# Layer-norm statistics on VectorE: the mean subtraction of the second half-columns is split from the scaling and issued earlier

A Trainium2 kernel in raw Bass, reviewed for correctness before it was run.

## The reference

~~~python
import math
import jax, jax.numpy as jnp
from jax import lax
import numpy as np
D_MODEL = 1024
BATCH = 1
SEQ = 512
DEPTH = 4
DEC_BATCH = 8
DEC_SEQ = 8
PAST_LEN = 1024
PAGE_SIZE = 128
N_MIXERS = 3
N_GMLP_LAYERS = (DEPTH + 2) // 3
N_CONV_LAYERS = (DEPTH + 1) // 3
N_MLA_LAYERS = DEPTH // 3
ALPHA = (2.0 * DEPTH) ** 0.25
BETA = (8.0 * DEPTH) ** -0.25
LN_EPS = 1e-5
RMS_EPS = 1e-6
GMLP_DIM = 2 * D_MODEL
GMLP_GROUPS = 8
GMLP_CHUNK = 128
CONV_WIDTH = 31
MLA_HEADS = 8
MLA_Q_RANK = 384
MLA_KV_RANK = 256
MLA_NOPE = 128
MLA_ROPE = 64
MLA_V = 128
ROPE_THETA = 10000.0
Q_BLOCK = 128
MLA_SCALE = (MLA_NOPE + MLA_ROPE) ** -0.5
FFN_DIM = ((8 * D_MODEL + 3 * 256 - 1) // (3 * 256)) * 256
kernel_name = 'hybrid_gmlp_conformer_mla_adaln_deepnorm_step'
def layer_norm(x, g, b):
    xf = x.astype(jnp.float32)
    mu = jnp.mean(xf, -1, keepdims=True)
    var = jnp.mean(jnp.square(xf - mu), -1, keepdims=True)
    return ((xf - mu) * lax.rsqrt(var + LN_EPS)).astype(x.dtype) * g + b
def rms_norm(x, g):
    xf = x.astype(jnp.float32)
    return (xf * lax.rsqrt(jnp.mean(jnp.square(xf), -1, keepdims=True) + RMS_EPS)).astype(x.dtype) * g
def rope(x, pos):
    half = x.shape[-1] // 2
    inv = ROPE_THETA ** (-jnp.arange(half, dtype=jnp.float32) / half)
    ang = pos.astype(jnp.float32)[:, None] * inv[None, :]
    cos = jnp.cos(ang)[None, :, None, :].astype(x.dtype)
    sin = jnp.sin(ang)[None, :, None, :].astype(x.dtype)
    x1, x2 = x[..., :half], x[..., half:]
    return jnp.concatenate([x1 * cos - x2 * sin, x2 * cos + x1 * sin], -1)
def adaln(c, w, b):
    m = (jax.nn.silu(c) @ w + b).reshape(c.shape[0], 6, 1, D_MODEL)
    return m[:, 0], m[:, 1], m[:, 2], m[:, 3], m[:, 4], m[:, 5]
def swiglu_ffn(h, wg, wu, wd):
    return (jax.nn.silu(h @ wg) * (h @ wu)) @ wd
def gmlp_mixer(h, w_in, ln_g, ln_b, w_s, b_s, w_out):
    bsz, t, _ = h.shape
    z = jax.nn.gelu(h @ w_in, approximate=False)
    u, v = z[..., :GMLP_DIM], z[..., GMLP_DIM:]
    v = layer_norm(v, ln_g, ln_b)
    l = min(t, GMLP_CHUNK)
    n = t // l
    cg = GMLP_DIM // GMLP_GROUPS
    causal = jnp.tril(jnp.ones((l, l), dtype=bool))
    w = jnp.where(causal[None], w_s[:, :l, :l], 0)
    vc = v.reshape(bsz, n, l, GMLP_GROUPS, cg)
    mixed = jnp.einsum('gts,bnsgc->bntgc', w, vc) + b_s[:, :l].T[None, None, :, :, None]
    y = (u * mixed.reshape(bsz, t, GMLP_DIM)) @ w_out
    return y, v
def conv_module(h, ctx, w_pw1, b_pw1, w_dw, b_dw, ln_g, ln_b, w_pw2, b_pw2):
    a = h @ w_pw1 + b_pw1
    a = a[..., :D_MODEL] * jax.nn.sigmoid(a[..., D_MODEL:])
    full = jnp.concatenate([ctx, a], 1)
    y = lax.conv_general_dilated(full, w_dw[:, None, :], window_strides=(1,), padding='VALID',
                                 dimension_numbers=('NWC', 'WIO', 'NWC'),
                                 feature_group_count=D_MODEL) + b_dw
    y = jax.nn.silu(layer_norm(y, ln_g, ln_b))
    return y @ w_pw2 + b_pw2, full[:, -(CONV_WIDTH - 1):]
def mla_project(h, pos, w_down, g_q, g_kv, w_uq, w_uk):
    bsz, t, _ = h.shape
    d = h @ w_down
    q_lat = rms_norm(d[..., :MLA_Q_RANK], g_q)
    ckv = rms_norm(d[..., MLA_Q_RANK:MLA_Q_RANK + MLA_KV_RANK], g_kv)
    kr = rope(d[..., MLA_Q_RANK + MLA_KV_RANK:][:, :, None, :], pos)[:, :, 0]
    q = (q_lat @ w_uq).reshape(bsz, t, MLA_HEADS, MLA_NOPE + MLA_ROPE)
    q_abs = jnp.einsum('bthn,chn->bthc', q[..., :MLA_NOPE], w_uk)
    q_rope = rope(q[..., MLA_NOPE:], pos)
    return q_abs, q_rope, ckv, kr
def mla_out(ctx, w_uv, w_o):
    bsz, t = ctx.shape[:2]
    o = jnp.einsum('bthc,chv->bthv', ctx, w_uv).reshape(bsz, t, MLA_HEADS * MLA_V)
    return o @ w_o
def mla_prompt_attend(q_abs, q_rope, ckv, kr):
    bsz, t = q_abs.shape[:2]
    nb = t // Q_BLOCK
    qa = q_abs.reshape(bsz, nb, Q_BLOCK, MLA_HEADS, MLA_KV_RANK).swapaxes(0, 1)
    qr = q_rope.reshape(bsz, nb, Q_BLOCK, MLA_HEADS, MLA_ROPE).swapaxes(0, 1)
    key_pos = jnp.arange(t)
    def block(args):
        qa_b, qr_b, start = args
        s = (jnp.einsum('bqhc,bkc->bhqk', qa_b, ckv)
             + jnp.einsum('bqhr,bkr->bhqk', qr_b, kr)).astype(jnp.float32) * MLA_SCALE
        q_pos = start + jnp.arange(Q_BLOCK)
        s = jnp.where(key_pos[None, :] <= q_pos[:, None], s, -jnp.inf)
        p = jax.nn.softmax(s, -1).astype(ckv.dtype)
        return jnp.einsum('bhqk,bkc->bqhc', p, ckv)
    ctx = lax.map(block, (qa, qr, jnp.arange(nb) * Q_BLOCK))
    return ctx.swapaxes(0, 1).reshape(bsz, t, MLA_HEADS, MLA_KV_RANK)
def mla_sample_attend(q_abs, q_rope, ckv_new, kr_new, ckv_past, kr_past):
    t = q_abs.shape[1]
    p_len = ckv_past.shape[1]
    s_past = (jnp.einsum('bqhc,bkc->bhqk', q_abs, ckv_past)
              + jnp.einsum('bqhr,bkr->bhqk', q_rope, kr_past)).astype(jnp.float32) * MLA_SCALE
    s_new = (jnp.einsum('bqhc,bkc->bhqk', q_abs, ckv_new)
             + jnp.einsum('bqhr,bkr->bhqk', q_rope, kr_new)).astype(jnp.float32) * MLA_SCALE
    s_new = jnp.where(jnp.tril(jnp.ones((t, t), dtype=bool)), s_new, -jnp.inf)
    p = jax.nn.softmax(jnp.concatenate([s_past, s_new], -1), -1).astype(ckv_new.dtype)
    return (jnp.einsum('bhqk,bkc->bqhc', p[..., :p_len], ckv_past)
            + jnp.einsum('bhqk,bkc->bqhc', p[..., p_len:], ckv_new))
def setup_inputs(seed: int = 0) -> dict:
    key = jax.random.key(seed)
    ks = iter(jax.random.split(key, 48))
    f32 = jnp.float32
    def nrm(shape, scale):
        return jax.random.normal(next(ks), shape, f32) * scale
    def gain(shape):
        return 1.0 + nrm(shape, 0.01)
    n_pages = PAST_LEN // PAGE_SIZE
    n_pool = (DEC_BATCH * n_pages * 5) // 4
    d = D_MODEL
    inputs = {}
    inputs['x_prompt'] = nrm((BATCH, SEQ, d), 1.0)
    inputs['x_sample'] = nrm((DEC_BATCH, DEC_SEQ, d), 1.0)
    inputs['cache_ckv'] = nrm((N_MLA_LAYERS, n_pool, PAGE_SIZE, MLA_KV_RANK), 1.0)
    inputs['cache_krope'] = nrm((N_MLA_LAYERS, n_pool, PAGE_SIZE, MLA_ROPE), 1.0)
    inputs['state_conv'] = nrm((N_CONV_LAYERS, DEC_BATCH, CONV_WIDTH - 1, d), 0.5)
    perm = jax.random.permutation(next(ks), n_pool)[:DEC_BATCH * n_pages]
    inputs['page_table'] = perm.reshape(DEC_BATCH, n_pages).astype(jnp.int32)
    inputs['c_prompt'] = nrm((BATCH, d), 1.0)
    inputs['c_sample'] = nrm((DEC_BATCH, d), 1.0)
    inputs['ada_w'] = nrm((DEPTH, d, 6 * d), d ** -0.5)
    inputs['ada_b'] = nrm((DEPTH, 6 * d), 0.01)
    inputs['ln_mix_g'] = gain((DEPTH, d))
    inputs['ln_mix_b'] = nrm((DEPTH, d), 0.01)
    inputs['ln_ffn_g'] = gain((DEPTH, d))
    inputs['ln_ffn_b'] = nrm((DEPTH, d), 0.01)
    inputs['ffn_w_gate'] = nrm((DEPTH, d, FFN_DIM), d ** -0.5)
    inputs['ffn_w_up'] = nrm((DEPTH, d, FFN_DIM), d ** -0.5 * BETA)
    inputs['ffn_w_down'] = nrm((DEPTH, FFN_DIM, d), FFN_DIM ** -0.5 * BETA)
    inputs['gmlp_w_in'] = nrm((N_GMLP_LAYERS, d, 2 * GMLP_DIM), d ** -0.5)
    inputs['gmlp_ln_g'] = gain((N_GMLP_LAYERS, GMLP_DIM))
    inputs['gmlp_ln_b'] = nrm((N_GMLP_LAYERS, GMLP_DIM), 0.01)
    inputs['gmlp_w_s'] = nrm((N_GMLP_LAYERS, GMLP_GROUPS, GMLP_CHUNK, GMLP_CHUNK), GMLP_CHUNK ** -0.5)
    inputs['gmlp_b_s'] = 1.0 + nrm((N_GMLP_LAYERS, GMLP_GROUPS, GMLP_CHUNK), 0.1)
    inputs['gmlp_w_out'] = nrm((N_GMLP_LAYERS, GMLP_DIM, d), GMLP_DIM ** -0.5 * BETA)
    inputs['conv_w_pw1'] = nrm((N_CONV_LAYERS, d, 2 * d), d ** -0.5)
    inputs['conv_b_pw1'] = nrm((N_CONV_LAYERS, 2 * d), 0.01)
    inputs['conv_w_dw'] = nrm((N_CONV_LAYERS, CONV_WIDTH, d), CONV_WIDTH ** -0.5)
    inputs['conv_b_dw'] = nrm((N_CONV_LAYERS, d), 0.01)
    inputs['conv_ln_g'] = gain((N_CONV_LAYERS, d))
    inputs['conv_ln_b'] = nrm((N_CONV_LAYERS, d), 0.01)
    inputs['conv_w_pw2'] = nrm((N_CONV_LAYERS, d, d), d ** -0.5 * BETA)
    inputs['conv_b_pw2'] = nrm((N_CONV_LAYERS, d), 0.01)
    inputs['mla_w_down'] = nrm((N_MLA_LAYERS, d, MLA_Q_RANK + MLA_KV_RANK + MLA_ROPE), d ** -0.5)
    inputs['mla_g_q'] = gain((N_MLA_LAYERS, MLA_Q_RANK))
    inputs['mla_g_kv'] = gain((N_MLA_LAYERS, MLA_KV_RANK))
    inputs['mla_w_uq'] = nrm((N_MLA_LAYERS, MLA_Q_RANK, MLA_HEADS * (MLA_NOPE + MLA_ROPE)), MLA_Q_RANK ** -0.5)
    inputs['mla_w_uk'] = nrm((N_MLA_LAYERS, MLA_KV_RANK, MLA_HEADS, MLA_NOPE), MLA_KV_RANK ** -0.5)
    inputs['mla_w_uv'] = nrm((N_MLA_LAYERS, MLA_KV_RANK, MLA_HEADS, MLA_V), MLA_KV_RANK ** -0.5 * BETA)
    inputs['mla_w_o'] = nrm((N_MLA_LAYERS, MLA_HEADS * MLA_V, d), (MLA_HEADS * MLA_V) ** -0.5 * BETA)
    return inputs
def reference(x_prompt, x_sample, cache_ckv, cache_krope, state_conv, page_table, c_prompt, c_sample,
              ada_w, ada_b, ln_mix_g, ln_mix_b, ln_ffn_g, ln_ffn_b, ffn_w_gate, ffn_w_up, ffn_w_down,
              gmlp_w_in, gmlp_ln_g, gmlp_ln_b, gmlp_w_s, gmlp_b_s, gmlp_w_out,
              conv_w_pw1, conv_b_pw1, conv_w_dw, conv_b_dw, conv_ln_g, conv_ln_b, conv_w_pw2, conv_b_pw2,
              mla_w_down, mla_g_q, mla_g_kv, mla_w_uq, mla_w_uk, mla_w_uv, mla_w_o):
    dec_b = x_sample.shape[0]
    past_len = page_table.shape[1] * cache_ckv.shape[2]
    pos_p = jnp.arange(x_prompt.shape[1])
    pos_s = past_len + jnp.arange(x_sample.shape[1])
    xp, xs = x_prompt, x_sample
    ckv_p_rows, kr_p_rows, ckv_s_rows, kr_s_rows = [], [], [], []
    conv_p_states, conv_s_states, gmlp_v_rows = [], [], []
    for i in range(DEPTH):
        kind, j = i % N_MIXERS, i // N_MIXERS
        sh1p, sc1p, g1p, sh2p, sc2p, g2p = adaln(c_prompt, ada_w[i], ada_b[i])
        sh1s, sc1s, g1s, sh2s, sc2s, g2s = adaln(c_sample, ada_w[i], ada_b[i])
        hp = xp * (1 + sc1p) + sh1p
        hs = xs * (1 + sc1s) + sh1s
        if kind == 0:
            op, _ = gmlp_mixer(hp, gmlp_w_in[j], gmlp_ln_g[j], gmlp_ln_b[j], gmlp_w_s[j], gmlp_b_s[j], gmlp_w_out[j])
            os_, v_s = gmlp_mixer(hs, gmlp_w_in[j], gmlp_ln_g[j], gmlp_ln_b[j], gmlp_w_s[j], gmlp_b_s[j], gmlp_w_out[j])
            gmlp_v_rows.append(v_s)
        elif kind == 1:
            ctx0 = jnp.zeros((xp.shape[0], CONV_WIDTH - 1, D_MODEL), xp.dtype)
            op, st_p = conv_module(hp, ctx0, conv_w_pw1[j], conv_b_pw1[j], conv_w_dw[j], conv_b_dw[j],
                                   conv_ln_g[j], conv_ln_b[j], conv_w_pw2[j], conv_b_pw2[j])
            os_, st_s = conv_module(hs, state_conv[j], conv_w_pw1[j], conv_b_pw1[j], conv_w_dw[j], conv_b_dw[j],
                                    conv_ln_g[j], conv_ln_b[j], conv_w_pw2[j], conv_b_pw2[j])
            conv_p_states.append(st_p)
            conv_s_states.append(st_s)
        else:
            qa, qr, ckv, kr = mla_project(hp, pos_p, mla_w_down[j], mla_g_q[j], mla_g_kv[j], mla_w_uq[j], mla_w_uk[j])
            op = mla_out(mla_prompt_attend(qa, qr, ckv, kr), mla_w_uv[j], mla_w_o[j])
            ckv_p_rows.append(ckv)
            kr_p_rows.append(kr)
            qa, qr, ckv, kr = mla_project(hs, pos_s, mla_w_down[j], mla_g_q[j], mla_g_kv[j], mla_w_uq[j], mla_w_uk[j])
            ckv_past = cache_ckv[j, page_table].reshape(dec_b, past_len, MLA_KV_RANK)
            kr_past = cache_krope[j, page_table].reshape(dec_b, past_len, MLA_ROPE)
            os_ = mla_out(mla_sample_attend(qa, qr, ckv, kr, ckv_past, kr_past), mla_w_uv[j], mla_w_o[j])
            ckv_s_rows.append(ckv)
            kr_s_rows.append(kr)
        xp = layer_norm(ALPHA * xp + g1p * op, ln_mix_g[i], ln_mix_b[i])
        xs = layer_norm(ALPHA * xs + g1s * os_, ln_mix_g[i], ln_mix_b[i])
        fp = swiglu_ffn(xp * (1 + sc2p) + sh2p, ffn_w_gate[i], ffn_w_up[i], ffn_w_down[i])
        fs = swiglu_ffn(xs * (1 + sc2s) + sh2s, ffn_w_gate[i], ffn_w_up[i], ffn_w_down[i])
        xp = layer_norm(ALPHA * xp + g2p * fp, ln_ffn_g[i], ln_ffn_b[i])
        xs = layer_norm(ALPHA * xs + g2s * fs, ln_ffn_g[i], ln_ffn_b[i])
    return (xp, xs, jnp.stack(ckv_p_rows), jnp.stack(kr_p_rows), jnp.stack(ckv_s_rows), jnp.stack(kr_s_rows),
            jnp.stack(conv_p_states), jnp.stack(conv_s_states), jnp.stack(gmlp_v_rows))
_drawn_inputs = setup_inputs
def setup_inputs(seed=0):
    import zlib
    import numpy as np
    out = dict(_drawn_inputs(seed))
    spreads = {}
    factors = {'cache_ckv': 8.0,
     'cache_krope': 8.0,
     'ada_b': 4.386,
     'ln_mix_g': 2.873,
     'ln_mix_b': 2.814,
     'ln_ffn_g': 2.961,
     'ln_ffn_b': 2.891,
     'gmlp_ln_g': 20.635,
     'gmlp_ln_b': 21.553,
     'gmlp_b_s': 3.036,
     'conv_b_pw1': 6.842,
     'conv_b_dw': 8.0,
     'conv_ln_g': 45.522,
     'conv_ln_b': 37.802,
     'conv_b_pw2': 8.0,
     'mla_g_q': 8.0,
     'mla_g_kv': 18.168,
     'mla_w_uq': 8.0,
     'mla_w_uk': 8.0}
    for name, (base, spread) in spreads.items():
        noise = np.random.default_rng([zlib.crc32(name.encode()), seed]).standard_normal(out[name].shape)
        drawn = base * np.exp(spread * noise) if base else spread * noise
        out[name] = __import__('jax').numpy.asarray(drawn.astype(out[name].dtype))
    for name, factor in factors.items():
        out[name] = (out[name] * factor).astype(out[name].dtype)
    return out
~~~

## The kernel before

This version passed the check below.

Parts that the change does not touch are left out, as marked.

~~~python
from contextlib import ExitStack
import numpy as np
import concourse.bass as bass
from concourse import mybir
F32 = mybir.dt.float32
F32R = mybir.dt.float32r
I32 = mybir.dt.int32
ACT = mybir.ActivationFunctionType
ALU = mybir.AluOpType
AX = mybir.AxisListType
P = 128
D = 1024
KT = D // P
SEQ = 512
DEC_B, DEC_T = 8, 8
NS = DEC_B * DEC_T
TOK = SEQ + NS
HALF = TOK // 2
HP = SEQ - HALF
TT = 5
DEPTH = 4
NC = 1 + DEC_B
ADA_M = 6 * KT
FFN = 2816
GDIM = 2048
GROUPS = 8
CW = 31
PE_TAPS = (12, 12, 12, 12, 12, 12, 16, 16)
CTX = CW - 1
HEADS, NOPE, ROPE, VD = 8, 128, 64, 128
QR, KVR = 384, 256
DOWN = QR + KVR + ROPE
PAGES, PAGE = 8, 128
PAST = PAGES * PAGE
R = HEADS * DEC_T
ALPHA = (2.0 * DEPTH) ** 0.25
LN_EPS, RMS_EPS = 1e-5, 1e-6
SCALE = (NOPE + ROPE) ** -0.5
NEG = -1e30
UNIT = 1024
SLOTS, BANKS = 5, 4
CP, ADA_PAIRS = 32, 24
ADA0, ADA1 = 3, 5
ADA_V = (0, 3, 3, 2, 2, 2, 2, 2)
ADA_LEAD = 3
ADA_FIRST = 4
# ... lines 47 to 50 left out
RING_T = 4
SCORE_BANKS = (4, 5, 2, 3)
C_ADA, C_LN, C_PW1, C_DW, C_CG, C_CB, C_PW2, C_C = 0, 192, 320, 336, 344, 352, 360, 368
C_END = C_C + NC * KT
FULL = CTX + SEQ + DEC_B * (CTX + DEC_T)
class Tally:
    def __init__(self, start=0):
        self.n = start
    def up(self, k=1):
        self.n += k
        return self.n
N_SETUP = 14
OUTS, VOUTS = 3, 8
def token_tile(t):
    return slice(TOK - P, TOK) if t == TT - 1 else slice(t * P, (t + 1) * P)
def half_cols(h):
    return slice(h * HALF, (h + 1) * HALF)
def trunk(nc, A, O):
    ctx = ExitStack()
    with ctx:
        def sem(name):
            return ctx.enter_context(nc.semaphore(name))
# ... lines 73 to 88 left out
        class Place:
            def __init__(self, start, nbytes, tag):
                self.at, self.end, self.tag = start, start + nbytes, tag
            def __call__(self, name, shape, dt=F32):
# ... lines 93 to 115 left out
        HB = 2 * KT * TOK * 4
# ... lines 117 to 122 left out
        LNB = 4 * TOK * 8
# ... lines 124 to 137 left out
        SB = nc.sbuf_usable_end - s_at
        HFB = 2 * 4 * HALF * 4
# ... lines 140 to 235 left out
        pb = ctx.enter_context(nc.psum_tensor("pb", [P, 8, 512], F32))
# ... lines 237 to 337 left out
        GU = ((0, 6), (6, 8), (14, 8))
        DCH = ((0, 256), (256, 256), (512, 192))
        class Plan:
            def __init__(self):
                self.srcs, self.words, self.freed, self.mark = [], [], [], {}
                self.products = 0
            def unit(self, *srcs):
# ... lines 345 to 347 left out
                return len(self.srcs) - 1
            def product(self, n, *done):
                self.products += n
                for u in done:
                    self.freed[u] = self.products
        plan = Plan()
        def plan_down_all(w, k0, kt):
            for m in range(KT):
                u = plan.unit(wcols(w, k0, k0 + kt, m * P, P))
                plan.product(2, u)
        def plan_down_norm(w, k0, kt, by_half=False):
            us = [plan.unit(wcols(w, k0, k0 + kt, m * P, P)) for m in range(4)]
            if by_half:
# ... lines 361 to 451 left out
        N_UNITS = len(plan.srcs)
# ... lines 453 to 482 left out
        def _(sp):
            for dst, src in loads[0::2]:
                sp.dma_start(dst, src).then_inc(const_in, 16)
            U = Tally()
            def load_to(end):
# ... lines 488 to 499 left out
            AP = Tally(KT)
            def ada_to(l, end):
                while AP.n < min(ADA_PAIRS * (l + 1), ADA_PAIRS * l + end):
# ... lines 503 to 507 left out
                    else:
                        buf, full = ada_w1[:, p % ADA1, :], ada_full1[p % ADA1]
                        if p >= ADA1:
                            sp.wait_ge(ada_used, AP.n - ADA1 + 1)
                    sp.dma_start(buf.unsqueeze(1), wcols(A["ada_w"][l], k, k + 1, g * 2048, 2048)).then_inc(full, 16)
                    AP.up()
            def ffn(l):
# ... lines 515 to 595 left out
        def _(pool):
            DG = Tally()
            def split_to(end):
                while U.n < end:
# ... lines 600 to 605 left out
                    nc.gpsimd.tensor_tensor(w_lo[:, s, 0:w], w_raw[:, s, 0:w], w_hi[:, s, 0:w].bitcast(F32),
                                            ALU.subtract).then_inc(split_lo, 1)
                    U.up()
            U = Tally()
            def conv(l):
                for m in range(KT):
# ... lines 612 to 624 left out
                    nc.gpsimd.tensor_tensor(prods[m % 2][:], win, one(wdT, m).unsqueeze(1).unsqueeze(1)
                                            .to_broadcast([P, DEC_B, DEC_T, CW]), ALU.mult).then_inc(prod_ready, 1)
                    if m:
                        pool.wait_ge(ysq_ready, m)
# ... lines 629 to 632 left out
                    if m == 3:
# ... lines 634 to 640 left out
                        nc.gpsimd.tensor_tensor(xs, xs, gbw[:, :, 1:NC].unsqueeze(3)
                                                .to_broadcast([P, KT, DEC_B, DEC_T]), ALU.add).then_inc(bias_in, 1)
            for l in range(DEPTH):
                if l % 3 == 1:
                    conv(l)
                elif l % 3 == 2:
                    split_to(plan.mark[l, "q"])
                    for q in range(4):
                        pool.wait_ge(ah_ready, q + 1)
                        hs = slice(2 * q, 2 * q + 2)
                        nc.gpsimd.tensor_tensor(a_lo[:, hs, 0:SEQ], qn[:, hs, 0:SEQ], a_hi[:, hs, 0:SEQ].bitcast(F32),
                                                ALU.subtract).then_inc(a_ready, 2)
                    pool.wait_ge(pg_used, 3)
            split_to(N_UNITS)
        @block.tensor
        def _(pe):
            pe.sem_inc(diag_free, 2)
            U, G, X, AR, PR, AT, AB = [Tally() for _ in range(7)]
# ... lines 659 to 665 left out
            HI, LO = Tally(), Tally()
# ... lines 667 to 704 left out
            def aux_bank():
                pe.wait_ge(aux_free, X.n + 1)
                return BANKS + X.n % BANKS
            def product(out, ks, w_at, m_hi, m_lo, w_moves=False):
                return part_product(out, ks, w_at, m_hi, m_lo, True, True, w_moves)
            def part_product(out, ks, w_at, m_hi, m_lo, first, end, w_moves=False):
                for q, k in enumerate(ks):
                    s, cols = w_at(k)
# ... lines 713 to 770 left out
            PT, YR, SQ, NT = Tally(), Tally(), Tally(), Tally(1)
# ... lines 772 to 778 left out
            def second_stats():
# ... lines 780 to 784 left out
                pe.wait_ge(part_ready, PT.n + 4)
                mm(mean_p, ones[:], part[:, 0, 1, cols], False, True).then_inc(mean_ready, 1)
                mm(sq_p, ones[:], part[:, 1, 1, cols], False, True).then_inc(aux_ready, 1)
                PT.up(4)
                YR.up(5)
# ... lines 790 to 822 left out
            def conv_stats(h):
# ... lines 824 to 828 left out
                pe.wait_ge(yc_ready, KT)
                mm(mean_p, ones[:], yc[:, KT - 1, cols], False, True).then_inc(mean_ready, 1)
                pe.wait_ge(ysq_ready, KT)
                mm(sq_p, ones[:], sqy[:, (KT - 1) % 2, cols], False, True).then_inc(aux_ready, 1)
            def down_norm(kt, turn=False, by_half=False, late=0, between=None, early=()):
                slots = list(early)
                if by_half and between is None:
# ... lines 836 to 875 left out
                for k0, k1 in ((0, kt // 2), (kt // 2, kt)):
# ... lines 877 to 880 left out
                    if k0 == 0:
                        pe.wait_ge(part_ready, PT.n + 3)
                        mm(mean_p, ones[:], part[:, 0, 1, cols], False, False)
                        pe.wait_ge(y_ready, YR.n + 4)
                        mm(mean_p, ones[:], xa[:, 7, cols], False, True).then_inc(mean_ready, 1)
                        mm(sq_p, ones[:], part[:, 1, 1, cols], False, False)
                        pe.wait_ge(sq_ready, SQ.n + 4)
                        mm(sq_p, ones[:], sq[:, 7, cols], False, True).then_inc(aux_ready, 1)
                last.then_inc(acc_ready, 1)
                G.up()
# ... lines 891 to 927 left out
            def gmlp(l):
# ... lines 929 to 932 left out
                for n, (gg, tt) in enumerate(first_order(GROUPS)):
# ... lines 934 to 940 left out
                    product(pb[:, b, 0:256], range(KT),
                            lambda k: (slots[gg][k // 4], slice(k % 4 * 256, k % 4 * 256 + 256)),
                            lambda k: h_hi[:, k, token_tile(tt)], lambda k: h_lo[:, k, token_tile(tt)],
                            w_moves=True).then_inc(acc_ready, 1)
                    G.up()
                    if l == 0 and tt == TT - 1:
# ... lines 947 to 955 left out
                def spatial(i):
# ... lines 957 to 959 left out
                    for tt in range(4):
                        last = mm(pb[:, b, tt * P:(tt + 1) * P], vn[:, g % 2, tt, mt * P:(mt + 1) * P],
                                  one(wsT, g), True, True)
                    last.then_inc(aux_ready, 1)
                    X.up()
                    b = aux_bank()
                    mm(pb[:, b, 0:NS], vn[:, g % 2, 4, mt * P:(mt + 1) * P], one(wssT, g),
                       True, True).then_inc(aux_ready, 1)
                    X.up()
                for ph in range(2):
# ... lines 970 to 979 left out
            VN = Tally()
            def conv(l):
# ... lines 982 to 1011 left out
                AR.up(16)
                down_norm(KT, by_half=True)
            def tok_major(chunk, tt, kts, hi, lo):
                slots, slot_of, n = chunk
                b = acc_bank()
                product(pb[:, b, 0:n], range(kts),
                        lambda k: (slots[slot_of(k)[0]], slice(slot_of(k)[1] * n, (slot_of(k)[1] + 1) * n)),
                        lambda k: hi[:, k, token_tile(tt)], lambda k: lo[:, k, token_tile(tt)],
                        w_moves=True).then_inc(acc_ready, 1)
                G.up()
            def mla(l):
# ... lines 1023 to 1065 left out
                def absorb(h):
                    pe.wait_ge(acc_free, BANKS + nope_done[h])
                    b = acc_bank()
                    for c in range(2):
                        last = mm(pb[:, b, c * NS:(c + 1) * NS], ukT[:, h, c * P:(c + 1) * P], qn[:, h, SEQ:],
                                  True, True)
                    last.then_inc(acc_ready, 1)
                    G.up()
# ... lines 1074 to 1102 left out
                def scores(i):
# ... lines 1104 to 1107 left out
                    for n in (2 * i, 2 * i + 1):
                        mm(pb[:, SCORE_BANKS[n % 4], 0:N], qn[:, n % HEADS, q], kn[:, n % HEADS, 0:N], True, False)
                    for n in (2 * i, 2 * i + 1):
                        r = slice(n % 2 * ROPE, (n % 2 + 1) * ROPE)
                        mm(pb[:, SCORE_BANKS[n % 4], 0:N], qrT[r, n % HEADS // 2, q], krT[r, 0:N], False, True
                           ).then_inc(sc_ready, 1)
                def turn_rows(n):
# ... lines 1115 to 1130 left out
                NA = 4 * HEADS
# ... lines 1132 to 1167 left out
                def sample_scores(p):
                    pe.wait_ge(acc_free, G.n + BANKS)
                    score_banks[p] = []
                    for q in range(3):
# ... lines 1172 to 1174 left out
                        for c in range(2):
                            for n in range(2):
                                k = pgT[:, n, c, k0:k1] if q < 2 else ckvT[:, c, k0:k1]
                                mm(pair_rows(b, n, k1 - k0), qas[:, c, 2 * p + n].rearrange("p h t -> p (h t)"), k,
                                   c == 0, False)
                        for n in range(2):
                            rows = slice(ROPE * n, ROPE * (n + 1))
                            k = pgrT[rows, k0:k1] if q < 2 else krT[rows, k0:k1]
                            last = mm(pair_rows(b, n, k1 - k0), qrs[rows, p].rearrange("p h t -> p (h t)"), k,
                                      False, True)
                        last.then_inc(aux_ready, 1)
                        X.up()
                def turn_context():
                    transposes([(c * P, scx[:, c * P:(c + 1) * P]) for c in range(2)])
                PAIRS = DEC_B // 2
# ... lines 1190 to 1227 left out
                AR.up(16)
                down_norm(KT, by_half=True, between=last_samples, early=early)
            for l in range(DEPTH):
                (gmlp, conv, mla)[l % 3](l)
# ... lines 1232 to 1240 left out
            for tt in range(TT):
                pe.wait_ge(xa_ready, 16 * 2 * DEPTH + (8 if tt < 2 else 16))
                cols = slice(tt * P, min((tt + 1) * P, TOK))
                for q in range(2):
                    b = aux_bank()
                    for i in range(4):
                        last = nc.tensor.transpose(pb[0:cols.stop - cols.start, b, i * P:(i + 1) * P],
                                                   xa[:, 4 * q + i, cols], ident[:])
                    last.then_inc(aux_ready, 1)
                    X.up()
        @block.scalar
        def _(act):
            fn = nc.scalar.activation
            G, Q, SV, VNA, KA = Tally(), Tally(), Tally(), Tally(), Tally()
            for dst, src in loads[1::2]:
                act.dma_start(dst, src).then_inc(const_in, 16)
            act.dma_start(x_in[:, 0:4, :], A["x_prompt"][0].rearrange("(t p) d -> p t d", p=P)).then_inc(x_full, 16)
            act.dma_start(x_in[0:NS, 4, :], A["x_sample"].rearrange("b t d -> (b t) d")).then_inc(x_full, 16)
            for p in range(KT):
                buf, full, _, _ = ada_place(p)
                act.dma_start(buf.unsqueeze(1), wcols(A["ada_w"][0], p, p + 1, 0, 2048)).then_inc(full, 16)
            G.up(2 * TT)
            act.wait_ge(coef_ready, 1)
# ... lines 1264 to 1266 left out
            YR, MN = Tally(), Tally()
            def square(m0, m1, h):
                act.wait_ge(y_ready, YR.up())
                fn(sq[:, m0:m1, half_cols(h)], xa[:, m0:m1, half_cols(h)], ACT.Square).then_inc(sq_ready, 1)
            def down_norm():
                square(0, 4, 0)
# ... lines 1273 to 1276 left out
            def deviation(t, h):
                b_mean, b_sq = stat_banks[t, h]
                act.wait_ge(mean_ready, MN.up())
                fn(sqt[:, h, :], pb[:, b_mean, 0:HALF], ACT.Square).then_inc(sq_ready, 1)
                act.wait_ge(var_ready, SV.up())
                fn(pb[:, b_sq, 0:HALF], pb[:, b_sq, 0:HALF], ACT.Sqrt, bias=epsl[:, 0:1]).then_inc(std_ready, 1)
            def apply(t, early, loads=None):
                for h in range(2):
# ... lines 1285 to 1289 left out
                    for g in range(2):
# ... lines 1291 to 1293 left out
                        for i in range(4):
# ... lines 1295 to 1297 left out
                            for dst in (hf[:, g, i, 0:w], h_hi[:, m, h * HALF:h * HALF + w]):
                                last = fn(dst, xa[:, m, h * HALF:h * HALF + w], ACT.Identity,
                                          scale=cs[:, t % RING_T, m, 0:1], bias=cb[:, t % RING_T, m, 0:1])
                        last.then_inc(hf_ready, 1)
# ... lines 1302 to 1307 left out
            def residuals(t):
                act.wait_ge(h_ready, 4 * (t + 1))
                for h in range(2):
                    for m in range(KT):
                        fn(xa[:, m, half_cols(h)], xa[:, m, half_cols(h)], ACT.Identity,
                           scale=ag[:, t, m:m + 1], bias=ab[:, t, m:m + 1]).then_inc(xa_ready, 1)
            def final():
                t = 2 * DEPTH
                for h in range(2):
                    deviation(t, h)
                    for m in range(KT):
                        if m % 2 == 0:
                            act.wait_ge(n_ready, 8 * t + 4 * h + m // 2 + 1)
                        fn(xa[:, m, half_cols(h)], xa[:, m, half_cols(h)], ACT.Identity,
                           scale=ag[:, t, m:m + 1], bias=ab[:, t, m:m + 1]).then_inc(xa_ready, 1)
                    if h == 0:
# ... lines 1324 to 1353 left out
            def gmlp(l):
# ... lines 1355 to 1379 left out
                for g in range(GROUPS):
                    for i in (2 * g, 2 * g + 1):
                        for h in range(2):
# ... lines 1383 to 1385 left out
                            if i >= 2 and h == 0:
                                act.wait_ge(a_ready, 8 + KA.n + 2 * (i - 1))
                            fn(u_sb[i % 2][:, half_cols(h)], pb[:, G.n % BANKS, 0:HALF], ACT.Gelu
                               ).then_inc(sg_ready, 1)
                            G.up()
# ... lines 1391 to 1412 left out
            def conv(l):
# ... lines 1414 to 1428 left out
                for h in range(2):
                    for g in range(2):
# ... lines 1431 to 1433 left out
                        for i in range(4):
                            m = 4 * g + i
                            if i % 2 == 0:
                                act.wait_ge(yn_ready, 2 * n + i // 2 + 1)
                            last = fn(hf[:, g, i, :], yc[:, m, half_cols(h)], ACT.Silu,
                                      scale=par[:, C_CG + m:C_CG + m + 1], bias=par[:, C_CB + m:C_CB + m + 1])
                        last.then_inc(hfc_ready, 1)
                KA.up(16)
                down_norm()
            def mla_loads():
# ... lines 1444 to 1446 left out
                act.dma_start(ukr[:], A["mla_w_uk"][0].rearrange("(c p) h n -> p c (h n)", p=P)
                              ).then_inc(mla_in, 16)
                act.dma_start(pt_sb[:], A["page_table"].rearrange("b g -> (b g)").unsqueeze(0)
                              ).then_inc(pt_in, 16)
            def mla(l):
# ... lines 1452 to 1494 left out
                NA = 4 * HEADS
                def expo(n):
                    N = (n // HEADS + 1) * P
# ... lines 1498 to 1509 left out
                for n in range(NA):
                    N = (n // HEADS + 1) * P
# ... lines 1512 to 1553 left out
        def _(dve):
            v = nc.vector
            G, X, XR, SG = Tally(), Tally(), Tally(), Tally()
            ST, SQ, GB = Tally(), Tally(), [Tally(), Tally()]
            def aux():
# ... lines 1559 to 1561 left out
                return b
            def split(hi, lo, src):
                v.tensor_copy(hi, src)
                dve.drain()
                return v.tensor_tensor(lo, src, hi.bitcast(F32), ALU.subtract)
            dve.sem_inc(acc_free, BANKS)
            dve.sem_inc(aux_free, BANKS)
# ... lines 1569 to 1579 left out
            for tt in range(TT):
                n = P if tt < 4 else NS
                for q in range(2):
                    dve.wait_ge(acc_ready, G.n + 1)
                    v.tensor_copy(xa[:, 4 * q:4 * q + 4, tt * P:tt * P + n],
                                  pb[:, G.n % BANKS, :].rearrange("p (m t) -> p m t", m=4)[:, :, 0:n]
                                  ).then_inc(acc_free, 1)
# ... lines 1587 to 1592 left out
            AG, AC, PR = Tally(), Tally(), Tally()
# ... lines 1594 to 1598 left out
            def ada_coefs(l, g):
                def add(dst, e):
                    return v.tensor_tensor(
                        dst.rearrange("p (j i) n -> p j i n", j=2),
                        pb[:, bk, :].rearrange("p (i j n) -> p j i n", i=4, j=4)[:, 2 * e:2 * e + 2, :, 0:NC],
                        par[:, ADA_M * l + 16 * g + KT * e:ADA_M * l + 16 * g + KT * (e + 1)]
                        .rearrange("p (j i) -> p j i", j=2).unsqueeze(3).to_broadcast([P, 2, 4, NC]), ALU.add)
                def scaled(t):
                    n = t % 2
                    tr = t % RING_T
                    if t:
                        gain, bias = [ln_rows(2 * (1 - n) + e, l - 1 + n).unsqueeze(2).to_broadcast([P, KT, NC])
                                      for e in range(2)]
                        dve.drain()
# ... lines 1613 to 1620 left out
                        v.tensor_scalar(cs[:, tr], mtmp[:], 1.0, None, ALU.add)
                AC.up()
                bk = aux()
                t0, t1 = 2 * l % RING_T, (2 * l + 1) % RING_T
                if g == 0:
                    add(cb[:, t0], 0)
                    add(mtmp[:], 1).then_inc(aux_free, 1)
                    scaled(2 * l)
                elif g == 1:
                    add(gate[:, t0], 0)
                    add(cb[:, t1], 1).then_inc(aux_free, 1)
                else:
                    add(mtmp[:], 0)
                    add(gate[:, t1], 1).then_inc(aux_free, 1)
                    scaled(2 * l + 1)
                dve.drain()
            def ada_pairs(l, n):
                for _ in range(n):
                    if PR.n % KT == 0 and AC.n < PR.n // KT:
                        ada_coefs(l, AC.n % 3)
                    PR.up()
                    if PR.n % KT == 0:
                        ada_copy()
            SQ, HF = Tally(), Tally()
            def add_norm(e, m, h):
                gp, gs = per_row(gate, e, m)
                dve.wait_ge(acc_ready, G.n + 1)
                ps = pb[:, G.n % BANKS, 0:HALF]
                w = HP if h else HALF
                y = one(xa, m, slice(h * HALF, h * HALF + w))
                if h:
                    v.tensor_tensor(bt(ps[:, HP:HALF]), bt(ps[:, HP:HALF]), gs, ALU.mult)
                last_ = v.scalar_tensor_tensor(out=y, in0=ps[:, 0:w], scalar=gp, in1=y, op0=ALU.mult, op1=ALU.add)
                if h:
                    dve.drain()
                    ys = one(xa, m, slice(SEQ, TOK))
                    last_ = v.tensor_tensor(ys, ys, ps[:, HP:HALF], ALU.add)
                last_.then_inc(acc_free, 1)
                G.up()
            def sums(n, m0, m1, h):
                v.reduce_sum(part[:, 0, n, half_cols(h)], xa[:, m0:m1, half_cols(h)].rearrange("p m t -> p t m"), AX.X)
            def squares(n, m0, m1, h, done):
                dve.wait_ge(sq_ready, SQ.n + done)
                v.reduce_sum(part[:, 1, n, half_cols(h)], sq[:, m0:m1, half_cols(h)].rearrange("p m t -> p t m"), AX.X)
                dve.drain().then_inc(part_ready, 1)
            class Stats:
                def __init__(self, h, done):
                    b_mean = BANKS + X.n % BANKS
                    X.up()
                    self.h, self.mean, self.rstd = h, pb[:, b_mean, 0:HALF], pb[:, aux(), 0:HALF]
                    dve.wait_ge(sq_ready, SQ.n + done)
                    v.tensor_tensor(self.rstd, self.rstd, sqt[:, h, :], ALU.subtract)
                    dve.drain()
                    v.tensor_scalar(self.rstd, self.rstd, 0.0, None, ALU.max).then_inc(var_ready, 1)
                def invert(self):
                    dve.wait_ge(std_ready, ST.up())
                    v.reciprocal(self.rstd, self.rstd)
                    dve.drain()
                def normalise(self, m0, m1, src=xa, done=n_ready):
                    x = src[:, m0:m1, half_cols(self.h)]
                    v.tensor_tensor(x, x, self.mean.unsqueeze(1).to_broadcast([P, m1 - m0, HALF]), ALU.subtract)
                    dve.drain()
                    v.tensor_tensor(x, x, self.rstd.unsqueeze(1).to_broadcast([P, m1 - m0, HALF]), ALU.mult
                                    ).then_inc(done, 1)
                    if m1 == KT:
                        dve.drain().then_inc(aux_free, 2)
            def samples(t, g):
                dve.drain()
                if t == 0:
                    dve.wait_ge(h_ready, g + 1)
                ms = slice(4 * g, 4 * g + 4)
                o = hf[:, g, :, HP:].rearrange("p i (b t) -> p i b t", b=DEC_B)
                x = xa[:, ms, SEQ:TOK].rearrange("p m (b t) -> p m b t", b=DEC_B)
                for src, coef, op in ((x, cs, ALU.mult), (o, cb, ALU.add)):
                    v.tensor_tensor(o, src, coef[:, t % RING_T, ms, 1:NC].unsqueeze(3)
                                    .to_broadcast([P, 4, DEC_B, DEC_T]), op)
                    dve.drain()
            def halves(h, g):
                dve.wait_ge(hf_ready, HF.up())
                ms = slice(4 * g, 4 * g + 4)
                if h:
                    v.tensor_copy(h_hi[:, ms, SEQ:], hf[:, g, :, HP:])
                    dve.drain()
                v.tensor_tensor(h_lo[:, ms, half_cols(h)], hf[:, g], h_hi[:, ms, half_cols(h)].bitcast(F32),
                                ALU.subtract).then_inc(h_ready, 1)
            def down_norm(e, early=None, turn=False, by_half=False, between=None):
                t = e + 1
                last = t == 2 * DEPTH
                dve.wait_ge(xa_ready, 16 * (e + 1))
                for m in range(4):
                    add_norm(e, m, 0)
                    if m == 3:
                        dve.drain().then_inc(y_ready, 1)
                    if not by_half:
                        add_norm(e, m, 1)
                    if turn and m == 1:
                        ada_coefs(e // 2 + 1, 2)
                    if between is not None and m == 1:
                        between()
                if by_half:
                    for m in range(4):
                        add_norm(e, m, 1)
                dve.drain().then_inc(y_ready, 1)
                sums(0, 0, 4, 0)
                add_norm(e, 4, 0)
                squares(0, 0, 4, 0, 1)
                add_norm(e, 5, 0)
                sums(0, 0, 4, 1)
                add_norm(e, 6, 0)
                dve.drain().then_inc(y_ready, 1)
                squares(0, 0, 4, 1, 2)
                sums(1, 4, 7, 0)
                add_norm(e, 7, 0)
                dve.drain().then_inc(y_ready, 1)
                squares(1, 4, 7, 0, 3)
                first = Stats(0, 5)
                first.invert()
                first.normalise(0, 2)
                first.normalise(2, 4)
                add_norm(e, 4, 1)
                first.normalise(4, 6)
                if not last:
                    halves(0, 0)
                first.normalise(6, KT)
                for m in range(5, KT):
                    add_norm(e, m, 1)
                dve.drain().then_inc(y_ready, 1)
                if not last:
                    halves(0, 1)
                sums(1, 4, 8, 1)
                squares(1, 4, 8, 1, 6)
                second = Stats(1, 7)
                second.invert()
                for g in range(2):
                    for m0 in (4 * g, 4 * g + 2):
                        second.normalise(m0, m0 + 2)
                    if not last:
                        samples(t, g)
                        if g == 0:
                            early()
                        halves(1, g)
                SQ.up(7)
            def down(e):
                dve.wait_ge(xa_ready, 16 * (e + 1))
                for m in range(KT):
                    for h in range(2):
                        add_norm(e, m, h)
            def gated_product(h, q):
                dve.wait_ge(acc_ready, G.n + 2)
                dve.wait_ge(sg_ready, SG.up())
                v.tensor_tensor(pr[:, q, :], pb[:, (G.n + 1) % BANKS, 0:HALF], sg[:, q, :], ALU.mult
                                ).then_inc(acc_free, 2)
                G.up(2)
            def gated_split(m, h, q):
                dve.drain()
                split(one(a_hi, m, half_cols(h)), one(a_lo, m, half_cols(h)), pr[:, q, :]).then_inc(a_ready, 1)
            def gated(m, h, q):
                gated_product(h, q)
                gated_split(m, h, q)
            def ffn_first():
                for m in range(2):
                    gated_product(0, m)
            def gate_up(first, count, fresh, l):
                more = l + 1 < DEPTH
                if fresh:
                    for m in range(2):
                        gated_split(m, 0, m)
                    ada_pairs(l + 1, ADA_FIRST * more)
                    for m in range(2):
                        gated(m, 1, m)
                for m in range(2 * fresh, count):
                    for h in range(2):
                        gated(m, h, h)
                    ada_pairs(l + 1, more * ada_behind(first + m))
            def gmlp_v(gg, tt):
                dve.wait_ge(v_ready, VV.up())
                v.bn_stats(bst[:, tt, gg, :], v_sb[:, tt, gg * 256:(gg + 1) * 256]).then_inc(acc_free, 1)
# ... lines 1798 to 1801 left out
            def gmlp(l):
                j = l // 3
                v.memset(wss_raw[:], 0.0).then_inc(ws_zero, 1)
                for n, (gg, tt) in enumerate(first_order(GROUPS)):
# ... lines 1806 to 1809 left out
                    if (gg, tt) == (2, TT - 1):
                        dve.wait_ge(ws_in, 160 * (j + 1))
                        v.tensor_tensor(ws_raw[:], ws_raw[:], tril[:].unsqueeze(1).to_broadcast([P, GROUPS, P]),
                                        ALU.mult)
                        v.tensor_tensor(wss_raw[:, :, NS:], wss_raw[:, :, NS:],
                                        tril[0:NS, 0:NS].unsqueeze(1).to_broadcast([NS, GROUPS, NS]), ALU.mult)
                        dve.drain().then_inc(ws_ready, 1)
                    if (gg, tt) == (4, 0):
# ... lines 1818 to 1832 left out
                def gains(g):
# ... lines 1834 to 1836 left out
                    for n, op in enumerate((ALU.mult, ALU.add)):
                        last_ = v.tensor_tensor(vn[:, gg], vn[:, gg],
                                                gbt[:, gg, n, :].unsqueeze(1).to_broadcast([P, TT, 256]), op)
                        dve.drain()
                    dve.sem_inc(vn_ready, 1)
                def gated_tile(i):
# ... lines 1843 to 1847 left out
                    v.tensor_tensor(pp.rearrange("p (c t) -> p c t", c=4), pp.rearrange("p (c t) -> p c t", c=4),
                                    bias.unsqueeze(1).to_broadcast([P, 4, P]), ALU.add)
                    v.tensor_tensor(bt(ps), bt(ps), bias[:, 0:DEC_T].unsqueeze(1).to_broadcast([P, DEC_B, DEC_T]),
                                    ALU.add)
                    dve.drain()
                    dve.wait_ge(sg_ready, SG.up(2))
                    parts = ((slice(0, SEQ), pp), (slice(SEQ, TOK), ps))
                    for cols, src in parts:
                        v.tensor_tensor(src, u_sb[q][:, cols], src, ALU.mult)
                    dve.drain()
                    for cols, src in parts:
                        v.tensor_copy(a_hi[:, m, cols], src)
                    dve.drain()
                    for cols, src in parts:
                        last_ = v.tensor_tensor(a_lo[:, m, cols], src, a_hi[:, m, cols].bitcast(F32), ALU.subtract)
                    dve.drain().then_inc(a_ready, 2)
                    dve.sem_inc(aux_free, 2)
# ... lines 1865 to 1879 left out
            VV, VO = Tally(), Tally()
# ... lines 1881 to 1896 left out
            def conv(l):
# ... lines 1898 to 1945 left out
                def parts(h, g):
                    dve.wait_ge(hfc_ready, 2 * h + g + 1)
                    ms = slice(4 * g, 4 * g + 4)
                    v.tensor_copy(a_hi[:, ms, half_cols(h)], hf[:, g])
                    dve.drain()
                    v.tensor_tensor(a_lo[:, ms, half_cols(h)], hf[:, g], a_hi[:, ms, half_cols(h)].bitcast(F32),
                                    ALU.subtract)
                    dve.drain().then_inc(a_ready, 4)
                def normalise(stats, g):
                    for m in (4 * g, 4 * g + 2):
                        stats.normalise(m, m + 2, yc, yn_ready)
                first, second = Stats(0, 1), Stats(1, 2)
                first.invert()
                normalise(first, 0)
                parts(0, 0)
                normalise(first, 1)
                second.invert()
                parts(0, 1)
                for g in range(2):
                    normalise(second, g)
                for g in range(2):
                    parts(1, g)
                SQ.up(2)
                dve.wait_ge(bias_in, 1)
                down_norm(2 * l, ffn_first, by_half=True)
            def down_tokens(c, tt):
                c0, n = DCH[c]
# ... lines 1973 to 1978 left out
            def mla(l):
# ... lines 1980 to 1990 left out
                def latents(n, t0, t1):
# ... lines 1992 to 2003 left out
                    dve.drain()
                    v.tensor_tensor(kr2[:, t0:t1, 0, 0:half], ra, rb, ALU.subtract)
                    dve.drain()
                    v.tensor_tensor(ra, x2, cos, ALU.mult)
# ... lines 2008 to 2013 left out
                def evac_latents(ks):
                    for k in ks:
                        for cols, src in ((slice(0, SEQ), slice(0, SEQ)), (slice(SEQ, TOK), slice(NS, P))):
                            split(ql_hi[:, k, cols], ql_lo[:, k, cols], pb[:, aux(), src]).then_inc(aux_free, 1)
                for i, (c, tt) in enumerate(first_order(len(DCH))):
                    if i < 4:
# ... lines 2020 to 2041 left out
                def rotate(tt):
                    q4 = qrt[:, tt, :].rearrange("p (h r) -> p h r", h=HEADS)
                    x1, x2 = q4[:, :, 0:half], q4[:, :, half:]
                    ra, rb = [rt[:, n, :].rearrange("p (h r) -> p h r", h=HEADS) for n in range(2)]
                    cos, sin = [rtab[:, tt, n * half:(n + 1) * half].unsqueeze(1).to_broadcast([P, HEADS, half])
                                for n in range(2)]
                    dve.drain()
                    v.tensor_tensor(ra, x1, cos, ALU.mult)
                    v.tensor_tensor(rb, x2, sin, ALU.mult)
                    dve.drain()
                    v.tensor_tensor(ra, ra, rb, ALU.subtract)
                    v.tensor_tensor(x2, x2, cos, ALU.mult)
                    dve.drain()
# ... lines 2055 to 2058 left out
                def evac_q(h, hf_):
                    dve.wait_ge(acc_ready, G.n + 1)
                    v.tensor_copy(qn[:, h, half_cols(hf_)], pb[:, G.n % BANKS, 0:HALF]).then_inc(acc_free, 1)
                    G.up()
                def evac_absorbed(h):
# ... lines 2064 to 2088 left out
                NA = 4 * HEADS
# ... lines 2090 to 2100 left out
                def scale_rows(n):
                    N = (n // HEADS + 1) * P
# ... lines 2103 to 2143 left out
                PAIRS = DEC_B // 2
# ... lines 2145 to 2179 left out
                dve.wait_ge(kv_out, 64)
                down_norm(2 * l, ffn_first, by_half=True, between=sample_values)
            for t in range(1, 2 * DEPTH):
                l, n = divmod(t, 2)
# ... lines 2184 to 2214 left out
INS = ["x_prompt", "x_sample", "cache_ckv", "cache_krope", "state_conv", "page_table", "c_prompt", "c_sample",
# ... lines 2216 to 2219 left out
OUTS_ = {
# ... lines 2221 to 2246 left out
def kernel(**inputs):
    import concourse.bacc as bacc
    from concourse.bass_utils import run_bass_kernel_spmd
    nc = bacc.Bacc("TRN2", target_bir_lowering=False, num_devices=1)
    arrays = {n: np.ascontiguousarray(inputs[n]) for n in INS} | constants()
    feeds, A, O = {}, {}, {}
    for name, a in arrays.items():
        feeds["in_" + name] = a
        A[name] = nc.dram_tensor("in_" + name, a.shape, mybir.dt.from_np(a.dtype), kind="ExternalInput").ap()
    for name, shape in OUTS_.items():
        O[name] = nc.dram_tensor("out_" + name, shape, F32, kind="ExternalOutput").ap()
# ... lines 2258 to 2261 left out
~~~

## The change

VectorE sits idle in the second half's `Stats` while ScalarE squares the mean and later takes the square root of the variance. The change moves the mean subtraction of the first four feature tiles into those two gaps. `normalise` then has only the multiplication by `rstd` left for those tiles. A new tally `MD` counts statistics groups, so that VectorE can wait on `mean_ready` directly.

~~~diff
--- before.py
+++ after.py
@@ -1662,25 +1662,39 @@
             def squares(n, m0, m1, h, done):
                 dve.wait_ge(sq_ready, SQ.n + done)
                 v.reduce_sum(part[:, 1, n, half_cols(h)], sq[:, m0:m1, half_cols(h)].rearrange("p m t -> p t m"), AX.X)
                 dve.drain().then_inc(part_ready, 1)
+            MD = Tally()
             class Stats:
-                def __init__(self, h, done):
+                def __init__(self, h, done, ahead=False):
                     b_mean = BANKS + X.n % BANKS
                     X.up()
                     self.h, self.mean, self.rstd = h, pb[:, b_mean, 0:HALF], pb[:, aux(), 0:HALF]
+                    self.centred = 0
+                    MD.up()
+                    if ahead:
+                        dve.wait_ge(mean_ready, MD.n)
+                        self.centre(0, 2, xa)
+                        self.centred = 2
                     dve.wait_ge(sq_ready, SQ.n + done)
                     v.tensor_tensor(self.rstd, self.rstd, sqt[:, h, :], ALU.subtract)
                     dve.drain()
                     v.tensor_scalar(self.rstd, self.rstd, 0.0, None, ALU.max).then_inc(var_ready, 1)
+                    if ahead:
+                        self.centre(2, 4, xa)
+                        self.centred = 4
+                def centre(self, m0, m1, src):
+                    x = src[:, m0:m1, half_cols(self.h)]
+                    v.tensor_tensor(x, x, self.mean.unsqueeze(1).to_broadcast([P, m1 - m0, HALF]), ALU.subtract)
                 def invert(self):
                     dve.wait_ge(std_ready, ST.up())
                     v.reciprocal(self.rstd, self.rstd)
                     dve.drain()
                 def normalise(self, m0, m1, src=xa, done=n_ready):
                     x = src[:, m0:m1, half_cols(self.h)]
-                    v.tensor_tensor(x, x, self.mean.unsqueeze(1).to_broadcast([P, m1 - m0, HALF]), ALU.subtract)
-                    dve.drain()
+                    if m0 >= self.centred:
+                        self.centre(m0, m1, src)
+                        dve.drain()
                     v.tensor_tensor(x, x, self.rstd.unsqueeze(1).to_broadcast([P, m1 - m0, HALF]), ALU.mult
                                     ).then_inc(done, 1)
                     if m1 == KT:
                         dve.drain().then_inc(aux_free, 2)
@@ -1748,9 +1762,9 @@
                 if not last:
                     halves(0, 1)
                 sums(1, 4, 8, 1)
                 squares(1, 4, 8, 1, 6)
-                second = Stats(1, 7)
+                second = Stats(1, 7, ahead=True)
                 second.invert()
                 for g in range(2):
                     for m0 in (4 * g, 4 * g + 2):
                         second.normalise(m0, m0 + 2)
~~~

## The check

The check is the build for the chip, then a run in the instruction-level simulator with its race detector on. The run must end, and the outputs must be finite and agree with the reference within bounds. The ways it can end:

A. it passes
B. a data race: two accesses to the same memory (SBUF, PSUM or DRAM) that nothing orders, a PSUM bank conflict among them
C. a semaphore race: a wait that different increments can meet, or an increment or clear that is not ordered with a wait and can change what the wait sees
D. deadlock or hang: instructions wait on each other for ever, whether the build finds the cycle, the simulator stops, or the run times out
E. NaN or inf turns up in an output or on the way
F. wrong values: finite, but they differ from the reference by more than the check allows
G. a read of memory that was never written or still holds another tile's data, or an access out of bounds
H. the build refuses the kernel: no space, an operand or instruction that the hardware rules do not allow, or a check of the builder such as low-precision accumulation
I. the chip stops the program with an error

## The review, before the run

**What moves.** With `ahead=True`, `centre(0, 2, xa)` runs before `dve.wait_ge(sq_ready, SQ.n + done)`, and `centre(2, 4, xa)` runs after the `var_ready` increment. Only `second = Stats(1, 7, ahead=True)` uses this.

**Mean bank, PE to VectorE.** `second_stats` ends the mean group with `.then_inc(mean_ready, 1)` and the square group with `aux_ready`. VectorE waits for `aux()` and then `mean_ready >= MD.n`, so the data has landed. PE gets the bank back only after `aux_free, 2` at `m1 == KT`. Safe.

**`MD` count.** `MD.up()` runs in every `Stats`: 2 for each of 8 layer norms plus 2 in conv, 18 in all. PE increments `mean_ready` once per half in `down_norm`, `second_stats` and `conv_stats`, in the same order. ScalarE's `MN` makes the same count. Only PE increments are visible, so the wait is unambiguous.

**Deadlock.** The second mean needs `part_ready` at `PT.n + 4`, which comes from `squares(1, 4, 8, 1, 6)`, already issued on VectorE. `mean_ready` needs nothing that VectorE does later. Safe.

**`xa[:, 0:4, half 1]` overwritten early.**
- ScalarE's `square(0, 4, 1)` reads it, and `squares(0, 0, 4, 1, 2)` already waited for that.
- The late `square(4, 8, 1)` reads tiles 4 to 7 and is covered by the wait for 6.
- PE's second statistics appear to read only `part`; in the statistics its visible direct `xa` read is tile 7 of half 0.
- `sums(0, 0, 4, 1)` came earlier on VectorE.
- ScalarE's half 0 work uses other columns, and its half 1 work waits for `n_ready`, which still comes from the multiplication.

**VectorE pipeline.** `centre(0, 2)` is followed by the drain after the variance subtraction. `centre(2, 4)` is followed by `invert`'s drain before any multiplication. Safe.

**Arithmetic.** `if m0 >= self.centred` with `centred = 4` skips (0,2) and (2,4) and centres (4,6) and (6,8). The first half and conv have `centred = 0`. Each tile is centred exactly once, with no change in rounding. `n_ready` still gets four increments per half.

**Mean bank, ScalarE against VectorE.** This is the place that deserves the least trust. `deviation` on ScalarE waits for `mean_ready` and runs `fn(sqt[:, h, :], pb[:, b_mean, 0:HALF], ACT.Square).then_inc(sq_ready, 1)`, a read of all 128 partitions of `b_mean`.

Before the change, every VectorE read of `self.mean` came after `sq_ready` at `SQ.n + 7`, and the seventh increment is this Square. One semaphore both delivered `sqt` and kept the engines apart on the bank. Now `centre(0, 2)` reads `b_mean` on VectorE before that wait. Both engines are released by the PE's matmuls, and no edge joins the two reads in either direction.

By estimate, `centre(0, 2)` covers 2 × 288 fp32 elements from PSUM, about 0.7 µs, and the Square about 0.4 µs. The early issue is meant to fill just that gap.

The Trainium skill's PSUM page says ScalarE and VectorE may not be on one bank and quadrant at once, that two reads count, and that colliding reads return wrong data. An ordinary byte-race check would ignore two reads. A bank-conflict check following the hardware rule would report this pair. `centre(2, 4)` is clear: it follows the Square through `sq_ready`, and ScalarE's concurrent Sqrt is on `b_sq`, another bank.

**Build.** The operand shapes are those of the old subtraction, and no memory is added.

The one open question is whether the detector counts read against read on a PSUM bank. The rest closes.

A 0.43, B 0.51, C 0.01, D 0.01, E 0.005, F 0.02, G 0.005, H 0.005, I 0.005.

Forecast: B

## The result

The version failed with a data race.

~~~text
PsumBankConflict: PSUM bank conflict (core 0): DVE READ(pb) and the earlier Activation READ(pb) both use PSUM bank 7, partitions 0-31, and nothing orders them: the earlier instruction is Activation instruction #221 and engine DVE is only synchronized with Activation instructions through #220. Two engines may not access one 2048-byte PSUM bank within the same 32-partition quadrant at the same time, reads included and whether or not their bytes overlap (here partitions 0-127 on Activation and 0-127 on DVE): the bank is one single-ported RAM per partition and the hardware does not arbitrate. On trn2 the NEFF runs to completion and NRT reports TRAINIUM_NC_ERROR_TYPE_PSUM_COLLISION (NRT_EXEC_COMPLETED_WITH_ERR, code 1004), a colliding read can return corrupted data and a colliding Activation or DVE write is mostly dropped; measured for every pairing of a PE write, an Activation read or write and a DVE read or write in one block, clean across quadrants and across banks. Order the two with a semaphore wait, or put them on different banks. (neuron-cc's scheduler fences such pairs, in a pass concourse does not run; Tile serializes the accesses to each PSUM bank.)
Prior Instruction I-28702 : ACT Activation wait:S[mean_ready]>=2 out=[dt.float32@sqt_75_set+288:[[576, 128], [1, 288]]] in=[dt.float32@pb_set+3584:[[4096, 128], [1, 288]], 0, 1, 0] func=ActivationFunctionType.Square  update:S[sq_ready]++1
Current Instruction I-31207 : DVE TensorTensor wait:S[mean_ready]>=2 out=[dt.float32@xa_51_set+288:[[4608, 128], [576, 2], [1, 288]]] in=[dt.float32@xa_51_set+288:[[4608, 128], [576, 2], [1, 288]], dt.float32@pb_set+3584:[[4096, 128], [0, 2], [1, 288]]] op=AluOpType.subtract 
~~~

## Why

**The pair that collides.** The tool names two reads of PSUM bank 7: an Activation `Square` into `sqt`, and a DVE `subtract` over `xa` with an input from `pb`. Both read `pb` at offset 3584, and 3584 / 512 = 7. Both cover partitions 0-127, and both carry `wait:S[mean_ready]>=2`.

**Where they come from.** The Square is in ScalarE's `deviation`: `fn(sqt[:, h, :], pb[:, b_mean, 0:HALF], ACT.Square).then_inc(sq_ready, 1)`. Its output starts at column 288, which is half 1.

The subtraction starts at column 288 of tile 0 and covers two tiles. That is the new `self.centre(0, 2, xa)`, reached from `second = Stats(1, 7, ahead=True)`. `MD.up()` runs once per `Stats`, so a value of 2 belongs to the second `Stats` that is built, in the first `down_norm`.

**How the order was lost.** PE finishes the mean and increments `mean_ready`. Both engines then take that semaphore value as leave to read the bank, VectorE after the `aux()` call that precedes its wait:

- ScalarE passes `act.wait_ge(mean_ready, MN.up())` and starts the Square.
- VectorE passes `dve.wait_ge(mean_ready, MD.n)` and starts `centre(0, 2)`.

Neither wait concerns the other reader. The first edge between them is `dve.wait_ge(sq_ready, SQ.n + done)`, and that now stands after the centring.

Before the change this wait came first. With `done` = 7 it covers seven ScalarE squares. `squares` and PE account for counts 1 to 4, the first `Stats` for 5, `squares(1, 4, 8, 1, 6)` for 6, and the half 1 Square for 7. Every VectorE read of `self.mean` was therefore behind the Square. The message fits the loss of that order: DVE is synchronized with Activation only through #220, and the Square is #221.

**What is not involved.** The flag test in `normalise`, the factored-out `centre` method and the `MD` count are not themselves at fault. `centre(2, 4)` sits after the `sq_ready` wait. The ScalarE work printed that it can overlap is `Sqrt` on `b_sq`, and the next of the four auxiliary banks after 7 is 4.

**Repair.** No repair is shown. The smallest one the evidence supports, not run, moves the wait above the early work:

~~~python
dve.wait_ge(sq_ready, SQ.n + done)
if ahead:
    self.centre(0, 2, xa)
    self.centred = 2
~~~

The `mean_ready` wait and `MD` then become redundant, because ScalarE's Square itself waits for `mean_ready`. By the code this is a cure: it puts the two reads in order. It gives up the first overlap, the one beside the Square. To keep `var_ready` early, `centre(0, 2)` could instead join `centre(2, 4)` after the `var_ready` increment, also not run.

**Not settled.** The run stopped at this first pair, so nothing shows what the later `down_norm` calls do. They execute the same lines and would meet the same lack of order. Nothing shows whether the two reads overlapped in time, or what values would have come out.

## On a chip

Yes, it can do harm whenever the two reads overlap in time, and both wait for the same `mean_ready` value. The Trainium skill's PSUM page reports that a ScalarE read and a VectorE read of one bank and quadrant raised `PSUM_COLLISION` on every execute of a test whose access streams were made to overlap, and that colliding readers mostly get wrong data; here that could spoil `sqt` or the centred `xa`. No run on a chip is shown, so whether the timing makes them overlap in this kernel is open.

## The review in hindsight

The forecast was right, and so was the place. The deciding step was to ask what the old position of the `sq_ready` wait had ordered besides `sqt`: "One semaphore both delivered `sqt` and kept the engines apart on the bank." From there, "no edge joins the two reads in either direction" is what the tool reported, bank and both instructions included. Clearing `centre(2, 4)` by its place after the wait is consistent with the message.

The real flaw is the weight. With the unordered pair already found, 0.43 was left for a pass on the doubt whether the detector counts read against read. The page it relied on includes such pairs as collisions, and the check's own category names a PSUM bank conflict. The estimate of 0.7 and 0.4 µs added nothing to the question of order.

## What to carry to other kernels

When an instruction is moved above a wait, list everything that wait ordered, not only the data it was named for. On PSUM, two engines that only read one bank in the same quadrant still need an order between them, so a producer's semaphore that releases two readers is not enough. Before filling an idle gap on one engine, look at which bank the other engine is using during that gap.
